# A change to a kernel

A Trainium2 kernel in raw Bass. Each change is traced through the code before it is run; then its result is given, and at the end why.

## The inputs

From the reference program:

~~~python
D_MODEL = 1024
BATCH = 1
SEQ = 512
DEPTH = 4
N_MIXERS = 3
N_A_LAYERS = (DEPTH + 2) // 3
N_B_LAYERS = (DEPTH + 1) // 3
N_C_LAYERS = DEPTH // 3
HEAD_DIM = 64
EPS = 1e-6
A_GROUPS = ((128, 1), (512, 4), (2048, 16))
A_N_GROUPS = len(A_GROUPS)
A_HEADS = 8
A_BLOCK = 128
A_IN = 3 * A_N_GROUPS * A_HEADS * HEAD_DIM
A_OUT = A_HEADS * HEAD_DIM
B_HEADS = 16
B_KV_HEADS = 4
B_IDX_HEADS = 8
B_IDX_DIM = 64
B_TOPK_MAX = 256
B_BLOCK = 128
B_SPLITS = (B_HEADS * HEAD_DIM, B_KV_HEADS * HEAD_DIM, B_KV_HEADS * HEAD_DIM,
            B_IDX_HEADS * B_IDX_DIM, B_IDX_DIM, B_IDX_HEADS)
B_IN = sum(B_SPLITS)
B_OUT = B_HEADS * HEAD_DIM
C_HEADS = 8
C_KDIM = 128
C_VDIM = 128
C_CONV = 4
C_CHUNK = 64
C_CONV_CH = 2 * C_HEADS * C_KDIM + C_HEADS * C_VDIM
C_SPLITS = (C_CONV_CH, C_HEADS * C_VDIM, C_HEADS, C_HEADS)
C_IN = sum(C_SPLITS)
C_OUT = C_HEADS * C_VDIM
D_FF = 4 * D_MODEL
NUM_BUCKETS = 32
MAX_DISTANCE = 2048
A_BIAS_COLS = A_N_GROUPS * A_HEADS
def setup_inputs(seed: int = 0) -> dict:
    key = jax.random.key(seed)
    ks = jax.random.split(key, 21)
    def nrm(k, shape, scale):
        return jax.random.normal(k, shape, jnp.float32) * scale
    def gain(k, shape):
        return 1.0 + 0.05 * jax.random.normal(k, shape, jnp.float32)
    dt = jnp.exp(jax.random.uniform(ks[20], (N_C_LAYERS, C_HEADS), jnp.float32, math.log(1e-3), math.log(1e-1)))
    return {
        'x': nrm(ks[0], (BATCH, SEQ, D_MODEL), 1.0),
        'rel_bias': nrm(ks[1], (NUM_BUCKETS, N_BIAS_COLS), 0.5),
        'norm_mix': gain(ks[2], (DEPTH, D_MODEL)),
        'norm_mlp': gain(ks[3], (DEPTH, D_MODEL)),
        'mlp_w1': nrm(ks[4], (DEPTH, D_MODEL, D_FF), D_MODEL ** -0.5),
        'mlp_w2': nrm(ks[5], (DEPTH, D_FF, D_MODEL), D_FF ** -0.5),
        'a_w_in': nrm(ks[6], (N_A_LAYERS, D_MODEL, A_IN), D_MODEL ** -0.5),
        'a_q_gain': gain(ks[7], (N_A_LAYERS, HEAD_DIM)),
        'a_k_gain': gain(ks[8], (N_A_LAYERS, HEAD_DIM)),
        'a_w_out': nrm(ks[9], (N_A_LAYERS, A_OUT, D_MODEL), A_OUT ** -0.5),
        'b_w_in': nrm(ks[10], (N_B_LAYERS, D_MODEL, B_IN), D_MODEL ** -0.5),
        'b_q_gain': gain(ks[11], (N_B_LAYERS, HEAD_DIM)),
        'b_k_gain': gain(ks[12], (N_B_LAYERS, HEAD_DIM)),
        'b_w_out': nrm(ks[13], (N_B_LAYERS, B_OUT, D_MODEL), B_OUT ** -0.5),
        'c_w_in': nrm(ks[14], (N_C_LAYERS, D_MODEL, C_IN), D_MODEL ** -0.5),
        'c_conv_w': nrm(ks[15], (N_C_LAYERS, C_CONV, C_CONV_CH), C_CONV ** -0.5),
        'c_a_log': jnp.log(jax.random.uniform(ks[16], (N_C_LAYERS, C_HEADS), jnp.float32, 1.0, 16.0)),
        'c_dt_bias': jnp.log(jnp.expm1(dt)),
        'c_o_gain': gain(ks[17], (N_C_LAYERS, C_VDIM)),
        'c_w_out': nrm(ks[18], (N_C_LAYERS, C_OUT, D_MODEL), C_OUT ** -0.5),
    }
def setup_inputs(seed=0):
    import zlib
    import numpy as np
    out = dict(_drawn_inputs(seed))
    spreads = {}
    factors = {'a_q_gain': 4.203, 'a_k_gain': 4.045, 'b_q_gain': 8.0, 'b_k_gain': 8.0, 'c_o_gain': 3.905}
    for name, (base, spread) in spreads.items():
        noise = np.random.default_rng([zlib.crc32(name.encode()), seed]).standard_normal(out[name].shape)
        drawn = base * np.exp(spread * noise) if base else spread * noise
        out[name] = __import__('jax').numpy.asarray(drawn.astype(out[name].dtype))
    for name, factor in factors.items():
        out[name] = (out[name] * factor).astype(out[name].dtype)
    return out
~~~

## The kernel

This version passes the check below. Parts that the changes do not touch are left out, as marked.

~~~python
import math
from contextlib import ExitStack
import concourse.bass as bass
import numpy as np
from concourse import mybir
F32 = mybir.dt.float32
F32R = mybir.dt.float32r
ALU = mybir.AluOpType
ACT = mybir.ActivationFunctionType
AX = mybir.AxisListType
P = 128
TOK = 512
NB = TOK // P
DM = 1024
CT = DM // P
DEPTH = 4
FF = 4 * DM
QUARTERS = FF // DM
CW = 256
EPS = 1e-6
HD = 64
A_HEADS, A_GROUPS = 8, ((128, 1), (512, 4), (2048, 16))
A_PAIRS = A_HEADS // 2
B_HEADS, B_KV, B_IDX = 16, 4, 8
TOPK = 128
C_HEADS = 8
BUCKETS = 32
BIAS_COLS = len(A_GROUPS) * A_HEADS + B_HEADS
MASKED = -1.0e30
TAKEN = -3.0e38
RW_B = TOK + P
A_NEAR, A_FAR, RW = RW_B, RW_B + 384, RW_B + 640
# ... lines 33 to 50 left out
NPARAM = G_CONV + 4 * 3 * C_HEADS
M_ID, M_ONES, M_HALVES = 0, 1, 2
M_CAUSAL, M_DECAY, M_PAST, M_LEVEL = 3, 4, 5, 6
# ... lines 54 to 59 stand in the diff
    for i in range(DEPTH):
        kind = KINDS[i]
        if kind == 0:
# ... lines 63 to 77 left out
def trunk(nc, x_in, rel_bias, params, c_gates, masks, bucket_rows, bias_mask, mlp_w1, mlp_w2,
          a_w_in, a_w_out, b_w_in, b_w_out, c_w_in, c_w_out, out, layers=range(DEPTH)):
    CHUNKS = [c for c in plan() if c[1] in layers]
# ... lines 81 to 90 left out
    def added(li, mlp):
        mixers = [CT if KINDS[i] == 2 else 2 * CT for i in layers]
        return CT * (1 + li * QUARTERS) + sum(mixers[:li + mlp])
    with ExitStack() as ctx:
        def sb(name, shape, dt=F32):
            return ctx.enter_context(nc.sbuf_tensor(name, shape, dt))
        def sem(name):
            return ctx.enter_context(nc.semaphore(name))
        x = sb("x", [P, CT, TOK])
        h_hi, h_lo = sb("h_hi", [P, CT, TOK], F32R), sb("h_lo", [P, CT, TOK], F32R)
# ... lines 101 to 104 left out
        par = sb("par", [P, NPARAM])
        com = sb("com", [P, COMMON_MASKS, P])
        halves_r = sb("halves_r", [P, P], F32R)
        eps_col, eps2_col, eps2p_col = (sb(name, [P, 1]) for name in ("eps_col", "eps2_col", "eps2p_col"))
        ident, ones, halves, causal = (com[:, k, :] for k in range(COMMON_MASKS))
        sq = [sb(f"sq{k}", [P, TOK])[:] for k in range(2)]
        ss, rs, em = (sb(name, [P, TOK])[:] for name in ("ss", "rs", "em"))
# ... lines 112 to 115 left out
        def part(n):
            a = arena[:, taken[0]:taken[0] + n]
            taken[0] += n
            assert taken[0] <= ARENA, taken[0]
            return a
# ... lines 121 to 123 left out
        relu_t = [part(TOK) for _ in range(2)]
        gsq = [part(TOK) for _ in range(2)]
        x_tok = part(NB * DM).rearrange("p (b n) -> p b n", b=NB)
        bias_rows = part(RW)
# ... lines 128 to 140 stand in the diff
        ln_done, rs_done = sem("ln_done"), sem("rs_done")
        hh_done, hl_done = sem("hh_done"), sem("hl_done")
        relu_done, gsq_done = sem("relu_done"), sem("gsq_done")
# ... lines 144 to 149 left out
        bias_mm, bias_added, bias_saved = sem("bias_mm"), sem("bias_added"), sem("bias_saved")
# ... lines 151 to 155 left out
        y_done = sem("y_done")
        yh_done, yl_done = sem("yh_done"), sem("yl_done")
        iw_turned, iw_ready = sem("iw_turned"), sem("iw_ready")
# ... lines 159 to 165 stand in the diff
        aln_done, alse_done, adelta_done = sem("aln_done"), sem("alse_done"), sem("adelta_done")
        aclamp_done, aexp_done, amix_step = sem("aclamp_done"), sem("aexp_done"), sem("amix_step")
        ay_done = sem("ay_done")
# ... lines 169 to 291 left out
        def norm_gain(m):
            return (G_MIX if m % 2 == 0 else G_MLP) + CT * layers[m // 2]
# ... lines 294 to 315 left out
        def b_masked(u):
            f, z, _ = b_unit(u)
# ... lines 318 to 324 left out
        def b_ended(i, s):
            lo, hi = b_fill(s)
# ... lines 327 to 349 left out
        def a_ended(i, G):
            lo, hi = a_share(G)
            return [x for j, x in enumerate(a_tiles(i)) if lo < 24 * j + 24 <= hi] if G >= 0 else []
# ... lines 353 to 357 left out
            return m.rearrange("p (j r) -> p r j", r=NB)
        def tanh_index(h, k):
# ... lines 360 to 365 stand in the diff
            def load(n, dst, src):
                sp.dma_start(dst, src).then_inc(raw_loaded[n % 2], 16)
            def rows(w, c0, cols, kt=CT, r0=0):
                return w[r0:r0 + kt * P, c0:c0 + cols].rearrange("(k p) n -> p k n", p=P)
            def chunk(n):
                stage, i, k, kt, _ = CHUNKS[n]
                r = raw[n % 2]
                wide = r.rearrange("p k n -> p (k n)").rearrange("p (k n) -> p k n", n=DM)
                if n >= 2:
                    sp.wait_ge(w_lo_done, n - 1)
# ... lines 376 to 385 left out
                elif stage == "bo":
                    z, c0 = k // 2, TOK * (k % 2)
                    for s in range(2):
                        r0 = (8 * z + 4 * s) * HD
                        src = b_w_out[0][r0:r0 + 4 * HD, c0:c0 + TOK].rearrange("(t p) n -> p t n", p=HD)
# ... lines 391 to 420 left out
            def mlp_chunks(i, n0, q):
                c_up = [sp.snap(q * DM + k * CW) for k in range(4)]
                r_down = c_up[0]
                free = [sp.snap(q * 8 + (n0 + k - 1)) for k in range(8)]
                for k in range(8):
                    if k < 4:
                        src = mlp_w1[i][:, bass.ds(c_up[k], CW)]
                    else:
                        src = mlp_w2[i][bass.ds(r_down, DM), (k - 4) * CW:(k - 3) * CW]
# ... lines 430 to 449 stand in the diff
                value = n + 1 if value is None else value
                pool.wait_ge(w_hi_done, value)
                s = n % 2
                for c in range(lo, hi, 2):
# ... lines 454 to 459 stand in the diff
                if m + 2 < N:
                    split(m + 2)
            def qk_scale(kind, Q, dst):
                pool.wait_ge(qrs_done, Q + 1)
                nc.gpsimd.tensor_tensor(dst, dst, mem[kind]["rs"], ALU.mult).then_inc(qk_ready, 1)
# ... lines 465 to 473 left out
                def part(G):
                    for k, n, t in a_ended(i, G - 1):
                        qk_scale(0, a_q(i, k, n, t), a_qk_tile(k, t - tile0[n]))
# ... lines 477 to 499 left out
            def mixer_b(i):
                n0, Q = first_chunk["bkw", i], q_first[i]
                def masked(u):
# ... lines 503 to 508 left out
                    nc.gpsimd.tensor_tensor(btm[t % 2][:, :, 0:n], bbias[f % 2][:, :, TOK - n:TOK],
                                            score[b].unsqueeze(1).to_broadcast([P, 2, n]), ALU.add).then_inc(tm_done, 1)
                pool.wait_ge(copied, copy_first[i] + 1)
                pool.wait_ge(rs_done, 2 * list(layers).index(i) + 1)
# ... lines 513 to 551 left out
            nc.gpsimd.memset(eps_col[:], EPS).then_inc(scaled, 1)
            nc.gpsimd.memset(eps2_col[:], EPS * EPS).then_inc(scaled, 1)
            nc.gpsimd.memset(eps2p_col[:], EPS * EPS * P).then_inc(scaled, 1)
# ... lines 555 to 574 left out
        def _(act):
            def rounding(n, raw_v=None, lin_v=None):
# ... lines 577 to 582 left out
                nc.scalar.activation(w_hi[s][:], raw[s][:], ACT.Copy).then_inc(w_hi_done, 1)
# ... lines 584 to 586 left out
            def prepare(m, c, x0):
                act.wait_ge(x_added, x0 + c + 1)
                gain = norm_gain(m) + c
                nc.scalar.activation(h_hi[:, c, :], x[:, c, :], ACT.Copy, scale=par[:, gain:gain + 1]).then_inc(hh_done, 1)
                if c >= 2 and on_pe(m):
                    act.wait_ge(sq_summed, summed_before(m) + c - 1)
# ... lines 593 to 598 stand in the diff
                if attention:
                    nc.scalar.activation(em, stat_bank[:], ACT.Identity, bias=eps2_col[:], scale=EPS / DM)
                    cols = rs_col[:, 0:2 * NB if kind == 0 else NB]
                    ins = nc.scalar.activation(cols, bank[6][:, 0:2 * NB if kind == 0 else NB], ACT.Ln,
                                               bias=eps_col[:], scale=1.0 / DM)
                if kind != 0:
                    ins = nc.scalar.activation(rs, stat_bank[:], ACT.Ln, bias=eps_col[:], scale=1.0 / DM)
                ins.then_inc(ln_done, 1)
                act.wait_ge(ln_done, m + 1)
                if attention:
                    ins = nc.scalar.activation(cols, cols, ACT.Exp, scale=-0.5)
                if kind != 0:
                    ins = nc.scalar.activation(rs, rs, ACT.Exp, scale=-0.5)
                ins.then_inc(rs_done, 1)
# ... lines 613 to 620 left out
            def hidden(j, g):
# ... lines 622 to 624 left out
                nc.scalar.activation(gsq[j % 2], relu_t[j % 2], ACT.Square).then_inc(gsq_done, 1)
                act.wait_ge(gsq_done, g[j + 1])
                nc.scalar.activation(g_hi[:, j, :], gsq[j % 2], ACT.Copy).then_inc(gh_done, 1)
            def mlp(li, i, m):
                n = first_chunk["mlp", i]
                T, G, X = tile0[n], 8 * QUARTERS * li, added(li, True)
# ... lines 631 to 643 left out
                G, X, n = G + 8 * q, X + 8 * q, n + 8 * q
# ... lines 645 to 649 left out
            def copy_tile(t, dst, src, **kw):
                act.wait_ge(lin_done, t + 1)
                nc.scalar.activation(dst, src, ACT.Copy, **kw).then_inc(copied, 1)
# ... lines 653 to 656 left out
            def qk_tile(kind, t, Q, dst, gain, query):
# ... lines 658 to 670 left out
                nc.scalar.activation(blocks(dst), src, ACT.Copy, scale=par[:, gain:gain + 1]).then_inc(q_evac, 1)
            def values(t, c, dst, far=False):
# ... lines 673 to 678 left out
                ins.then_inc(copied, 1)
            def sq_high(Q):
# ... lines 681 to 683 left out
                nc.scalar.activation(sq_parts(Q)[0], mem[0]["sq"][0], ACT.Copy).then_inc(qhi_done, 1)
            def qk_rms(kind, Q):
# ... lines 686 to 689 left out
                nc.scalar.activation(r, stat_bank[:], ACT.Ln, scale=1.0 / HD).then_inc(qln_done, 1)
                act.wait_ge(qln_done, Q + 1)
                nc.scalar.activation(r, r, ACT.Exp, scale=-0.5).then_inc(qrs_done, 1)
            def load_pair_bias(i, f):
                F = first_pair[i] + f
                if F >= 2:
                    act.wait_ge(al_done, 16 * (F - 1))
                for half in range(2):
                    for row, off, n, c in ((0, 0, 2 * P, A_NEAR), (1, 2 * P, P, A_FAR), (2, 3 * P, P, A_FAR)):
                        src = bass.AP(bias_dram.tensor, (row * A_HEADS + 2 * f + half) * RW + c, [[1, P], [1, n]])
                        nc.scalar.dma_start(abias[f % 2][:, half, off:off + n], src).then_inc(abias_loaded[f % 2], 16)
            def mixer_a(li, i):
# ... lines 702 to 710 left out
                def group_values(g):
                    n = chunk_at["av", i, 2 * g + 1]
                    for b in range(NB):
                        act.wait_ge(lin_done, tile0[n] + b // 2 + 1)
                        r = b + (NB if g else 0)
                        nc.scalar.activation(av[:, b, TOK * g:TOK * g + TOK], bank[2 + b][:], ACT.Copy,
                                             scale=rs_col[:, r:r + 1]).then_inc(copied, 1)
                def part(G):
                    for k, n, t in a_ended(i, G - 1):
                        qk_rms(0, a_q(i, k, n, t))
                    for x in a_ended(i, G):
                        qk(*x)
                        ended(*x)
                def probs(u):
                    f, c = u // A_PAIR_UNITS, 2 * (u % A_PAIR_UNITS)
                    for half in range(2):
                        act.wait_ge(al_done, 2 * (U0 + u) + half + 1)
                        t = al[u % 4][:, half, 0:P * a_blocks(u)]
                        nc.scalar.activation(t, t, ACT.Exp, bias=a_stat(f, 0)[:, c + half:c + half + 1], scale=-1.0,
                                             accum_out=a_stat(f, 1)[:, c + half:c + half + 1]).then_inc(ap_done, 1)
# ... lines 731 to 739 stand in the diff
                        qk_rms(0, Q + k - 1)
                    sq_high(Q + k)
# ... lines 742 to 747 left out
                for s in range(A_UNITS + 6):
# ... lines 749 to 755 left out
                    if 2 <= s < A_UNITS + 2 and s - 2 >= 3 * A_PAIR_UNITS:
# ... lines 757 to 759 left out
                        nc.scalar.activation(apt[u % 3], bank[4 + u % 2][:], ACT.Copy).then_inc(at_copied, 1)
                    if z == 2 and f:
                        act.wait_ge(aclamp_done, F0 + f)
                        nc.scalar.activation(asg, adl, ACT.Exp, scale=-1.0).then_inc(aexp_done, 1)
# ... lines 764 to 766 left out
                        nc.scalar.activation(asg, asg, ACT.Exp, scale=-1.0).then_inc(aexp_done, 1)
                    part(2 * s)
                    part(2 * s + 1)
                    if z == 4 and f:
                        act.wait_ge(ay_done, F0 + f)
                        nc.scalar.activation(g_hi[:, f - 1, :], o_near[(f - 1) % 2], ACT.Copy).then_inc(yh_done, 1)
                round_ahead(chunk_at["ao", i, 0])
            def mixer_b(li, i):
                n0, Q = first_chunk["bkw", i], q_first[i]
                t0 = tile0[n0]
                def load_bias(f):
                    if f >= 2:
                        act.wait_ge(l_done, 8 * (f - 1))
                    for half in range(2):
                        row = 3 * A_HEADS + 8 * (f // 4) + f % 4 + 4 * half
                        src = bass.AP(bias_dram.tensor, row * RW, [[1, P], [1, TOK]])
                        nc.scalar.dma_start(bbias[f % 2][:, half, :], src).then_inc(bbias_loaded[f % 2], 16)
                def index_relu(p):
# ... lines 785 to 788 left out
                    nc.scalar.activation(brelu[p % 6][:, 0:n], bank[2 + p % 2][:, 0:n], ACT.Relu,
                                         scale=HD ** -0.5).then_inc(idx_relu, 1)
# ... lines 791 to 868 left out
            def mixer_c(li, i):
# ... lines 870 to 913 left out
                def output_squares(h):
                    act.wait_ge(o_done, h + 1)
                    nc.scalar.activation(csq[0], bank[2][:], ACT.Square).then_inc(osq_done, 1)
                def output_norm(h):
                    act.wait_ge(osum_done, h + 1)
                    nc.scalar.activation(ors, sum_bank(h)[:], ACT.Ln, bias=eps2p_col[:], scale=1.0 / P).then_inc(oln_done, 1)
                    act.wait_ge(oln_done, h + 1)
                    nc.scalar.activation(ors, ors, ACT.Exp, scale=-0.5).then_inc(ors_done, 1)
                def high(h):
                    act.wait_ge(y32_done, h + 1)
                    nc.scalar.activation(g_hi[:, h, :], on, ACT.Copy).then_inc(yh_done, 1)
# ... lines 925 to 927 left out
                for h in range(C_HEADS):
# ... lines 929 to 938 left out
                    nc.scalar.activation(Tm, bk4(2), ACT.Copy).then_inc(t_init, 1)
                    if nxt:
                        c_tanh(i, [(h + 1, 1)])
                    for k in range(1, LEVELS):
                        act.wait_ge(w_done, 6 * h + k)
                        nc.scalar.activation(Wm, bk4(3), ACT.Copy).then_inc(w_copied, 1)
# ... lines 945 to 963 left out
                    nc.scalar.activation(wt, bk4(wt_bank(h)), ACT.Copy, scale=-1.0).then_inc(wt_copied, 1)
# ... lines 965 to 970 left out
                    if c == 1:
                        act.preload_act_table_set("natural_log_exp_and_others")
# ... lines 973 to 996 stand in the diff
                n0 = out_chunk(i)
# ... lines 998 to 1023 stand in the diff
                        if not on_pe(m):
                            sum_square(m, c - 1)
            def hidden(t, g):
                for j in range(8):
# ... lines 1028 to 1030 left out
                    nc.vector.scalar_tensor_tensor(relu_t[j % 2], lin_bank[j % 2][:], 0.0, rs, ALU.max,
                                                   ALU.mult).then_inc(relu_done, 1)
                    dve.wait_ge(gh_done, g[j + 1])
                    nc.vector.tensor_tensor(g_lo[:, j, :], gsq[j % 2], g_hi[:, j, :].bitcast(F32),
                                            ALU.subtract).then_inc(gl_done, 1)
            def mlp(li, i, m):
                T, G, X = tile0[first_chunk["mlp", i]], 8 * QUARTERS * li, added(li, True)
                dve.wait_ge(rs_done, 2 * li + 2)
                with dve.Fori(0, QUARTERS - 1) as q:
# ... lines 1040 to 1042 left out
                    for c in range(CT):
                        dve.wait_ge(lin_done, t[8 + c + 1])
                        nc.vector.tensor_tensor(x[:, c, :], x[:, c, :], lin_bank[c % 2][:], ALU.add).then_inc(x_added, 1)
# ... lines 1046 to 1049 left out
            def add_eps(kind, Q, query):
                sqs, blocks, e = mem[kind]["sq"], lambda m: m, em
                sq_ = sqs[Q % len(sqs)]
                if kind == 0:
                    what, far = query
                    blocks, e = by_block, by_class(em) if far else by_block(em)
                    if what == "query":
                        e = e[:, :, ::-1]
                elif query:
                    blocks, e = by_block, reversed_blocks(em)
                dve.wait_ge(qsq_raw, Q + 1)
                nc.vector.tensor_tensor(blocks(sq_), blocks(sq_), e, ALU.add).then_inc(qsq_done, 1)
            def sq_low(Q):
                hi, lo = sq_parts(Q)
                dve.wait_ge(qhi_done, opening[Q] + 1)
                nc.vector.tensor_tensor(lo, mem[0]["sq"][0], hi.bitcast(F32), ALU.subtract).then_inc(qlo_done, 1)
# ... lines 1066 to 1117 left out
                def part(G):
                    for k, n, t in a_ended(i, G):
                        add_eps(0, a_q(i, k, n, t), ("query" if t == tile0[n] else "key", k % 3 > 0))
# ... lines 1121 to 1310 left out
            def mixer_c(li, i):
# ... lines 1312 to 1366 left out
                for h in range(C_HEADS):
# ... lines 1368 to 1374 left out
                    ins.then_inc(age_done, 1)
# ... lines 1376 to 1430 left out
                for c in range(NB - 1):
                    state_step(LAST, c)
                    if c == 0:
# ... lines 1434 to 1465 stand in the diff
                s, j = n % 2, t - tile0[n]
                b = lin_bank[t % 2]
                a_hi, a_lo = acts
                steps = []
                if tok is None or tok == "quad":
                    cols = slice(P * j, P * j + P)
                    first = 0 if tok is None else kt * (CHUNKS[n][2] // 2)
                    for c in range(kt):
                        for w, a in ((w_hi, a_hi), (w_hi, a_lo), (w_lo, a_hi)):
                            if tok == "quad":
                                lhsT = w[s][:].rearrange("p k n -> p (k n)")[:, TOK * c + P * j:TOK * c + P * j + P]
                            else:
                                lhsT = w[s][:, c, cols]
                            steps.append((b[:], lhsT, a[:, first + c, :], first + c, len(steps) == 0,
                                          len(steps) == 3 * kt - 1))
                else:
                    for tb in (2 * j, 2 * j + 1):
                        for c in range(kt):
                            for z, (w, a) in enumerate(((w_hi, a_hi), (w_hi, a_lo), (w_lo, a_hi))):
                                lhsT = a[:, c, P * tb:P * tb + P]
# ... lines 1486 to 1492 stand in the diff
                for k in range(lo, hi):
# ... lines 1494 to 1499 stand in the diff
            H = (h_hi, h_lo)
            def norm(m, columns=False):
                pe.wait_ge(ss_added, ss_before(m) + 7)
                mm = nc.tensor.matmul(stat_bank[:], ones, ss, start=True, stop=True)
                if columns:
                    for b in range(2 * NB if columns == "classes" else NB):
                        cols = ss[:, P * b:P * b + P] if b < NB else by_class(ss)[:, b - NB, :]
                        mm = nc.tensor.matmul(bank[6][:, b:b + 1], cols, ones[:, 0:1], start=True, stop=True)
                mm.then_inc(norm_sum, 1)
            def out_ahead(i, j, lo, hi):
# ... lines 1510 to 1513 left out
            def square_sum(m, c):
                pe.wait_ge(sq_done, 8 * m + c + 1)
                mm = nc.tensor.matmul(stat_bank[:], ones, sq[c % 2], start=c == 0, stop=c == CT - 1)
                mm.then_inc(sq_summed if c < CT - 1 else norm_sum, 1)
            def joined(i, j, pairs, lo, hi):
# ... lines 1519 to 1521 left out
                if lo == 0:
                    pe.wait_ge(w_lo_done, n0 + 1)
                    pe.wait_ge(*evac[t - 2])
                for k in range(lo, hi):
                    f, z = pairs[k // 3], k % 3
                    if f >= 2 and z == 0:
                        pe.wait_ge(w_lo_done, n0 + 2)
# ... lines 1529 to 1536 left out
            def out_proj(li, i):
# ... lines 1538 to 1551 left out
                for k in range(4):
                    for j in range(2):
                        lo = 24 * (kt - 1) // kt if k == 0 else 0
                        product(n0 + k, tile0[n0 + k] + j, (g_hi, g_lo), kt, lo, 24, yl_done, y_first[i], None)
            def mlp_quarter(n, v_h, v_lo, v_x, v_relu, v_g, beside=None):
                for k in range(8):
                    s = (n + k) % 2
                    for j in range(2):
                        t = 2 * k + j
                        if j == 0:
                            pe.wait_ge(w_lo_done, v_lo[k])
                        if t < 2:
                            pe.wait_ge(x_added, v_x[t - 1])
                        elif t < 10:
                            pe.wait_ge(relu_done, v_relu[t - 1])
                        else:
                            pe.wait_ge(x_added, v_x[t - 9])
                        a_hi, a_lo = (h_hi, h_lo) if k < 4 else (g_hi, g_lo)
                        for c in range(CT):
                            if k == 0 and j == 0:
                                pe.wait_ge(hl_done, v_h + c + 1)
                            if k == 4 and j == 0:
                                pe.wait_ge(gl_done, v_g[c + 1])
                            for z, (w, a) in enumerate(((w_hi, a_hi), (w_hi, a_lo), (w_lo, a_hi))):
# ... lines 1576 to 1600 stand in the diff
                if Q:
                    pe.wait_ge(qln_done, Q)
                if spread[0]:
                    pe.wait_ge(aclamp_done, spread[0])
                summed[0] = Q + 1
                if Q in opening:
                    hi, lo = sq_parts(Q)
                    nc.tensor.matmul(stat_bank[:], halves_r[:], hi, start=True, stop=False)
                    nc.tensor.matmul(stat_bank[:], halves_r[:], lo, start=False, stop=True).then_inc(ssq_done, 1)
                    return
                sqs = mem[kind]["sq"]
                nc.tensor.matmul(stat_bank[:], halves, sqs[Q % len(sqs)], start=True, stop=True).then_inc(ssq_done, 1)
            def mixer_a(li, i):
# ... lines 1614 to 1620 stand in the diff
                            sum_qk(0, Q + 5)
                        pe.wait_ge(w_lo_done, n + 1)
                        s = n % 2
                        quads = [w[s][:].rearrange("p k n -> p (k n)").rearrange("p (k n) -> p k n", n=TOK)
                                 for w in (w_hi, w_lo)]
                        for b in range(NB):
                            if g and half == 0:
                                pe.wait_ge(copied, copy_first[i] + 4 * (g - 1) + b + 1)
                            for c in range(4):
                                for z, (w, a) in enumerate(((0, h_hi), (0, h_lo), (1, h_hi))):
# ... lines 1631 to 1636 left out
                def fill(G):
                    lo, hi = a_share(G)
# ... lines 1639 to 1644 left out
                def scores(u):
# ... lines 1646 to 1660 left out
                    else:
                        cols = slice(P * (z - NB), P * (z - NB) + P)
# ... lines 1663 to 1696 left out
                def difference(f):
# ... lines 1698 to 1700 left out
                    for z in range(A_PAIR_UNITS):
                        for half in range(2):
# ... lines 1703 to 1705 left out
                            mm = nc.tensor.matmul(out, lse[:, c:c + 1].to_broadcast([P, HD]), ident[:, ::-1], start=z == 0,
                                                  stop=z == A_PAIR_UNITS - 1)
                    mm.then_inc(adelta_done, 1)
                    spread[0] = F0 + f + 1
                for k in range(6):
                    n = chunk_at["aqk", i, k // 2]
# ... lines 1712 to 1720 stand in the diff
                for s in range(A_UNITS + 4):
                    f, z = divmod(s, A_PAIR_UNITS)
                    if 3 <= s < A_UNITS + 3:
# ... lines 1724 to 1730 left out
                    for j, lo, hi in A_EARLY.get(s, ()):
                        joined(i, j, (0, 1, 2), lo, hi)
# ... lines 1733 to 1836 left out
            def mixer_c(li, i):
# ... lines 1838 to 2008 left out
                for c in range(NB):
                    if c:
                        from_state(LAST, c)
                    if c < 3:
                        fill(C_HEADS, 15 + c, 16 + c)
# ... lines 2014 to 2046 stand in the diff
    part = np.log(d / np.float32(exact)) / np.float32(math.log(2048 / exact)) * np.float32(BUCKETS - exact)
    large = np.minimum(exact + part.astype(np.int32), BUCKETS - 1)
    return np.where(dist < exact, dist, large)
def constants():
    r, c = np.arange(P)[:, None], np.arange(P)[None, :]
    masks = np.zeros((NMASK, P, P), np.float32)
    masks[M_ID] = r == c
    masks[M_ONES] = 1.0
    masks[M_HALVES] = r // HD == c // HD
    masks[M_CAUSAL] = np.where(c > P - 1 - r, MASKED, 0.0)
    masks[M_DECAY] = np.where(r > c, MASKED, 0.0)
    masks[M_PAST] = r <= c
# ... lines 2059 to 2075 left out
def layout(inputs):
    masks, bucket_rows, bias_mask = constants()
    params = np.concatenate([
# ... lines 2079 to 2102 left out
~~~

## The check

Each version is built for the chip and then run in the instruction-level simulator with its race detector on. The run must end, and the outputs must be finite and agree with the reference within bounds. A version can fail by a data race, a semaphore race, a deadlock, NaN or inf, wrong values, a read of memory that it has not written, or a refusal by the build. The simulator fills memory that was never written with NaN and refuses most reads of bytes that still belong to an earlier tile.

## Change 1, to the kernel above

~~~diff
--- before.py
+++ after.py
@@ -54,6 +54,7 @@
 LEVELS = 7
 NMASK = M_LEVEL + LEVELS
 COMMON_MASKS = 4
+OUT_PARTS = ((0, 4), (4, 6), (6, 8))
 KINDS = (0, 1, 2, 0)
 def plan():
     chunks = []
@@ -128,13 +129,16 @@
         rb_in = part(BIAS_COLS)
         bucket_sb = part(RW)
         bmask_sb = part(RW)
+        first_sq = relu_t + gsq + [part(TOK) for _ in range(4)]
         bank = [ctx.enter_context(nc.psum_tensor(f"bank{k}", [P, TOK], F32)) for k in range(8)]
         lin_bank = bank[0:2]
         stat_bank = bank[7]
         bias_dram = nc.dram_tensor("bias_scratch", [BIAS_COLS, RW], F32, kind="Internal").ap()
         raw_loaded = [sem(f"raw_loaded{s}") for s in range(2)]
         w_hi_done, w_lo_done, lin_done = sem("w_hi_done"), sem("w_lo_done"), sem("lin_done")
-        const_loaded, x_loaded = sem("const_loaded"), sem("x_loaded")
+        par_loaded, com_loaded, bias_in_loaded = sem("par_loaded"), sem("com_loaded"), sem("bias_in_loaded")
+        x_loaded = [sem(f"x_loaded{s}") for s in range(2)]
+        w_lo_first = sem("w_lo_first")
         x_turned, x_added = sem("x_turned"), sem("x_added")
         sq_done, ss_added, norm_sum = sem("sq_done"), sem("ss_added"), sem("norm_sum")
         sq_summed = sem("sq_summed")
@@ -159,7 +163,8 @@
         idx_done, idx_relu, idx_acc = sem("idx_done"), sem("idx_relu"), sem("idx_acc")
         topk_step, mask_ready, tm_done = sem("topk_step"), sem("mask_ready"), sem("tm_done")
         scaled = sem("scaled")
-        out_turned, out_copied, out_saved = sem("out_turned"), sem("out_copied"), sem("out_saved")
+        out_turned, out_copied = sem("out_turned"), [sem(f"out_copied{e}") for e in range(2)]
+        out_saved = sem("out_saved")
         as_done, al_done, ap_done, ar_done = sem("as_done"), sem("al_done"), sem("ap_done"), sem("ar_done")
         an_done, at_turned, at_copied = sem("an_done"), sem("at_turned"), sem("at_copied")
         apv_done, ao_done = sem("apv_done"), sem("ao_done")
@@ -360,6 +365,15 @@
             if k == 3:
                 return min(4 * h + 9, 24 + h)
             return k + (3 * h if h < 2 else 4 * h - 2)
+        def out_bank(k, b):
+            return bank[2 + b] if k == 0 else bank[(6, 7, 2, 3)[b]]
+        def copy_out(engine, e, k, b, a, z):
+            engine.wait_ge(out_turned, k + 1)
+            src, dst = out_bank(k, b)[:, P * (a % 4):P * (a % 4 + z - a)], x_tok[:, b, P * a:P * z]
+            if e:
+                nc.scalar.activation(dst, src, ACT.Copy).then_inc(out_copied[e], 1)
+            else:
+                nc.vector.tensor_copy(dst, src).then_inc(out_copied[e], 1)
         block = ctx.enter_context(nc.Block())
         @block.sync
         def _(sp):
@@ -430,20 +444,30 @@
                     src = src.rearrange("(k p) n -> p k n", p=P)
                     sp.wait_ge(w_lo_done, free[k])
                     load(n0 + k, raw[(n0 + k) % 2][:], src)
-            sp.dma_start(com[:], masks[0:COMMON_MASKS * P, :].rearrange("(k p) n -> p k n", p=P)).then_inc(const_loaded, 16)
-            for b in range(NB):
-                sp.dma_start(x_tok[:, b, :], x_in[b * P:(b + 1) * P, :]).then_inc(x_loaded, 16)
+            sp.dma_start(com[:, 0, :], masks[0:P, :]).then_inc(x_loaded[0], 16)
+            for s in range(2):
+                cols = slice(TOK * s, TOK * s + TOK)
+                sp.dma_start(x_tok[:, :, cols], x_in[:, cols].rearrange("(b p) n -> p b n", p=P)).then_inc(x_loaded[s], 16)
             for i in layers:
                 n = min(first_chunk[s, j] for s, j in first_chunk if j == i)
                 n_mlp = first_chunk["mlp", i]
                 for k in range(n, n_mlp):
+                    if k == 1:
+                        rest = masks[P:COMMON_MASKS * P, :].rearrange("(k p) n -> p k n", p=P)
+                        sp.dma_start(com[:, 1:, :], rest).then_inc(com_loaded, 16)
+                    if k == 2:
+                        sp.dma_start(bucket_sb[0:BUCKETS, :], bucket_rows).then_inc(bias_in_loaded, 16)
+                        sp.dma_start(rb_in[0:BUCKETS, :], rel_bias).then_inc(bias_in_loaded, 16)
+                        sp.dma_start(bmask_sb[0:BIAS_COLS, :], bias_mask).then_inc(bias_in_loaded, 16)
                     chunk(k)
                 with sp.Fori(0, QUARTERS) as q:
                     mlp_chunks(i, n_mlp, q)
-            for b in range(NB):
-                sp.wait_ge(out_copied, 2 * b + 2)
-                sp.dma_start(out[b * P:(b + 1) * P, :], x_tok[:, b, :]).then_inc(out_saved, 16)
-            sp.wait_ge(out_saved, 16 * NB)
+            blocks = out.rearrange("(b p) n -> p b n", p=P)
+            for k, (a, z) in enumerate(OUT_PARTS):
+                for e in range(2):
+                    sp.wait_ge(out_copied[e], 2 * k + 2)
+                    sp.dma_start(blocks[:, e::2, a * P:z * P], x_tok[:, e::2, a * P:z * P]).then_inc(out_saved, 16)
+            sp.wait_ge(out_saved, 32 * len(OUT_PARTS))
         @block.gpsimd
         def _(pool):
             def split(n, value=None, lo=0, hi=CT):
@@ -454,6 +478,8 @@
                     k = slice(c, c + 2)
                     ins = nc.gpsimd.tensor_tensor(w_lo[s][:, k, :], raw[s][:, k, :], w_hi[s][:, k, :].bitcast(F32),
                                                   ALU.subtract)
+                    if n == 0 and c + 2 < CT:
+                        ins.then_inc(w_lo_first, 1)
                 if hi == CT:
                     ins.then_inc(w_lo_done, 1)
             def split_ahead(m):
@@ -593,6 +619,12 @@
                 elif c >= 2:
                     act.wait_ge(ss_added, ss_before(m) + max(1, c - 2))
                 nc.scalar.activation(sq[c % 2], x[:, c, :], ACT.Square).then_inc(sq_done, 1)
+            def high_x(c):
+                act.wait_ge(x_added, c + 1)
+                gain = norm_gain(0) + c
+                nc.scalar.activation(h_hi[:, c, :], x[:, c, :], ACT.Copy, scale=par[:, gain:gain + 1]).then_inc(hh_done, 1)
+            def square_x(c):
+                nc.scalar.activation(first_sq[c], x[:, c, :], ACT.Square).then_inc(sq_done, 1)
             def norm(m, kind):
                 act.wait_ge(norm_sum, m + 1)
                 attention = kind in (0, 1)
@@ -731,9 +763,16 @@
                 def logs(f):
                     act.wait_ge(ap_done, 2 * (U0 + 8 * f + 8))
                     nc.scalar.activation(a_stat(f, 3), a_stat(f, 1), ACT.Ln).then_inc(aln_done, 1)
-                load_pair_bias(i, 0)
+                if li:
+                    load_pair_bias(i, 0)
+                else:
+                    act.wait_ge(bias_added, 1)
+                    nc.scalar.dma_start(bias_dram, bias_rows[0:BIAS_COLS, :]).then_inc(bias_saved, 16)
                 act.wait_ge(rs_done, 2 * li + 1)
                 for k in range(6):
+                    if li == 0 and k == 2:
+                        act.wait_ge(bias_saved, 16)
+                        load_pair_bias(i, 0)
                     n = chunk_at["aqk", i, k // 2]
                     qk(k // 2, n, tile0[n] + k % 2)
                     if k:
@@ -973,24 +1012,23 @@
                 output_squares(LAST)
                 output_norm(LAST)
                 high(LAST)
-            act.dma_start(par[:], params).then_inc(const_loaded, 16)
-            act.dma_start(bucket_sb[0:BUCKETS, :], bucket_rows).then_inc(const_loaded, 16)
-            act.dma_start(rb_in[0:BUCKETS, :], rel_bias).then_inc(const_loaded, 16)
-            act.dma_start(bmask_sb[0:BIAS_COLS, :], bias_mask).then_inc(const_loaded, 16)
+            act.dma_start(par[:], params).then_inc(par_loaded, 16)
             act.preload_act_table_set("natural_log_exp_and_others")
-            act.wait_ge(const_loaded, 80)
-            nc.scalar.activation(halves_r[:], halves, ACT.Copy)
+            act.wait_ge(par_loaded, 16)
             nc.scalar.activation(par[:, G_AQ:G_AQ + 2], par[:, G_AQ:G_AQ + 2], ACT.Copy, scale=-HD ** -0.5).then_inc(scaled, 1)
             nc.scalar.activation(par[:, G_BQ:G_BQ + 1], par[:, G_BQ:G_BQ + 1], ACT.Copy, scale=-HD ** -0.5).then_inc(scaled, 1)
             nc.scalar.activation(par[:, G_CONV:NPARAM], par[:, G_CONV:NPARAM], ACT.Copy, scale=0.5).then_inc(scaled, 1)
             act.wait_ge(scaled, 6)
-            act.wait_ge(bias_added, 1)
-            nc.scalar.dma_start(bias_dram, bias_rows[0:BIAS_COLS, :]).then_inc(bias_saved, 16)
             for c in range(CT):
-                prepare(0, c, 0)
+                high_x(c)
+                if 1 <= c <= 3:
+                    square_x(c - 1)
                 if c in (3, 7):
                     rounding(c // 4)
-            act.wait_ge(bias_saved, 16)
+            for c in range(3, CT):
+                square_x(c)
+            act.wait_ge(com_loaded, 16)
+            nc.scalar.activation(halves_r[:], halves, ACT.Copy).then_inc(scaled, 1)
             for li, i in enumerate(layers):
                 norm(2 * li, KINDS[i])
                 (mixer_a, mixer_b, mixer_c)[KINDS[i]](li, i)
@@ -998,26 +1036,35 @@
                 residual(n0, added(li, True) - CT, 2 * li + 1)
                 norm(2 * li + 1, None)
                 mlp(li, i, 2 * li + 2 if li + 1 < len(layers) else None)
+            for k, (a, z) in enumerate(OUT_PARTS):
+                for b in (1, 3):
+                    copy_out(act, 1, k, b, a, z)
         @block.vector
         def _(dve):
-            def sum_square(m, c):
+            def sum_square(m, c, squares=None):
                 if c == 0:
                     return
+                squares = [sq[k % 2] for k in range(CT)] if squares is None else squares
                 dve.wait_ge(sq_done, 8 * m + c + 1)
                 if c >= 2:
                     dve.wait_ge(ss_added, ss_before(m) + c - 1)
-                nc.vector.tensor_tensor(ss, sq[0] if c == 1 else ss, sq[c % 2], ALU.add).then_inc(ss_added, 1)
+                nc.vector.tensor_tensor(ss, squares[0] if c == 1 else ss, squares[c], ALU.add).then_inc(ss_added, 1)
             def low_x(m, c):
                 gain = norm_gain(m) + c
                 dve.wait_ge(hh_done, 8 * m + c + 1)
                 nc.vector.scalar_tensor_tensor(h_lo[:, c, :], x[:, c, :], par[:, gain:gain + 1],
                                                h_hi[:, c, :].bitcast(F32), ALU.mult, ALU.subtract).then_inc(hl_done, 1)
+            def copies_out(k):
+                for b in (0, 2):
+                    copy_out(dve, 0, k, b, *OUT_PARTS[k])
             def residual(t0, x0, m):
                 for c in range(CT + 1):
                     if c < CT:
                         dve.wait_ge(lin_done, t0 + c + 1)
                         nc.vector.tensor_tensor(x[:, c, :], x[:, c, :], lin_bank[(t0 + c) % 2][:],
                                                 ALU.add).then_inc(x_added, 1)
+                    if m is None and c in (5, 6):
+                        copies_out(c - 5)
                     if m is not None and c:
                         dve.wait_ge(x_added, x0 + c)
                         low_x(m, c - 1)
@@ -1434,32 +1481,28 @@
                         silu(LAST, 3)
                 output(LAST)
                 low(LAST)
+            for c in range(CT + 2):
+                if c < CT:
+                    dve.wait_ge(x_turned, c + 1)
+                    nc.vector.tensor_copy(x[:, c, :], bank[2 + c % 4][:]).then_inc(x_added, 1)
+                if c >= 2:
+                    dve.wait_ge(x_added, c - 1)
+                    low_x(0, c - 2)
+            for c in range(1, CT):
+                sum_square(0, c, first_sq)
+            dve.wait_ge(bias_in_loaded, 48)
             dve.wait_ge(bias_mm, 1)
             for k in range(3):
                 a, z = TOK * k, min(RW, TOK * k + TOK)
-                ins = nc.vector.tensor_tensor(bias_rows[0:BIAS_COLS, a:z], bank[(2, 3, 6)[k]][0:BIAS_COLS, 0:z - a],
+                ins = nc.vector.tensor_tensor(bias_rows[0:BIAS_COLS, a:z], bank[2 + k][0:BIAS_COLS, 0:z - a],
                                               bmask_sb[0:BIAS_COLS, a:z], ALU.add)
             ins.then_inc(bias_added, 1)
-            for c in range(CT):
-                dve.wait_ge(x_turned, c + 1)
-                nc.vector.tensor_copy(x[:, c, :], bank[4 + c % 2][:]).then_inc(x_added, 1)
-                if c:
-                    dve.wait_ge(x_added, c)
-                    low_x(0, c - 1)
-                    sum_square(0, c - 1)
-            dve.wait_ge(x_added, CT)
-            low_x(0, CT - 1)
-            sum_square(0, CT - 1)
             for li, i in enumerate(layers):
                 (mixer_a, mixer_b, mixer_c)[KINDS[i]](li, i)
                 n0 = out_chunk(i)
                 residual(tile0[n0], added(li, True) - CT, 2 * li + 1)
                 mlp(li, i, 2 * li + 2 if li + 1 < len(layers) else None)
-            for b in range(NB):
-                for half in range(2):
-                    k = 2 * b + half
-                    dve.wait_ge(out_turned, k + 1)
-                    nc.vector.tensor_copy(x_tok[:, b, half * 512:half * 512 + 512], bank[4 + k % 2][:]).then_inc(out_copied, 1)
+            copies_out(2)
         @block.tensor
         def _(pe):
             def product(n, t, acts, kt, lo, hi, act_sem, act0, tok):
@@ -1486,7 +1529,7 @@
                                 steps.append((b[:, CW * (tb % 2):CW * (tb % 2) + CW], lhsT,
                                               w[s][:, c, :], c, c + z == 0, c == kt - 1 and z == 2))
                 lo, hi = lo * len(steps) // 24, hi * len(steps) // 24
-                if lo == 0:
+                if lo == 0 and t > 0:
                     pe.wait_ge(w_lo_done, n + 1)
                     if t >= 2 and evac[t - 2][0] is not None:
                         pe.wait_ge(*evac[t - 2])
@@ -1494,6 +1537,8 @@
                     o, lhsT, rhs, c, start, stop = steps[k]
                     if act_sem is not None and (k == 0 or steps[k - 1][3] < c) :
                         pe.wait_ge(act_sem, act0 + c + 1)
+                    if t == 0 and k % 6 == 0:
+                        pe.wait_ge(w_lo_first, c // 2 + 1) if c < CT - 2 else pe.wait_ge(w_lo_done, 1)
                     mm = nc.tensor.matmul(o, lhsT, rhs, start=start, stop=stop)
                 if hi == len(steps):
                     mm.then_inc(lin_done, 2 if CHUNKS[n][0] == "cab" else 1)
@@ -1576,25 +1621,58 @@
                                 mm = nc.tensor.matmul(lin_bank[j][:], w[s][:, c, P * j:P * j + P], a[:, c, :],
                                                       start=c + z == 0, stop=c == CT - 1 and z == 2)
                         mm.then_inc(lin_done, 1)
-                        if t == 0 and beside is not None:
-                            beside()
+                        if beside is not None:
+                            beside(t)
             def mlp_norm(li, i):
                 if KINDS[i] == 0:
                     square_sum(2 * li + 1, CT - 2)
                     square_sum(2 * li + 1, CT - 1)
                 else:
                     norm(2 * li + 1)
+            def turn_out(c):
+                for b in range(NB):
+                    mm = nc.tensor.transpose(out_bank(c // 4, b)[:, P * (c % 4):P * (c % 4) + P],
+                                             x[:, c, P * b:P * b + P], ident)
+                if c + 1 in [z for _, z in OUT_PARTS]:
+                    mm.then_inc(out_turned, 1)
+            def out_beside(t):
+                X = added(len(layers), False) - CT
+                if t == 12:
+                    pe.wait_ge(x_added, X + 3)
+                    for c in range(3):
+                        turn_out(c)
+                if t == 13:
+                    pe.wait_ge(x_added, X + 4)
+                    turn_out(3)
+                if t == 14:
+                    pe.wait_ge(out_copied[0], 2)
+                    pe.wait_ge(out_copied[1], 2)
+                    pe.wait_ge(x_added, X + 6)
+                    turn_out(4)
+                    turn_out(5)
+                if t == 15:
+                    for c in (6, 7):
+                        pe.wait_ge(x_added, X + c + 1)
+                        turn_out(c)
             def mlp(li, i):
                 n = first_chunk["mlp", i]
                 G, X = 8 * QUARTERS * li, added(li, True)
                 v_g = {k: G + k for k in range(1, 9)}
+                def norm_beside(t):
+                    if t == 0:
+                        mlp_norm(li, i)
                 mlp_quarter(n, 8 * (2 * li + 1), [n + k + 1 for k in range(8)], {k: X + k for k in range(-1, 7)}, v_g, v_g,
-                            lambda: mlp_norm(li, i))
-                with pe.Fori(1, QUARTERS) as q:
+                            norm_beside)
+                looped = QUARTERS - (li + 1 == len(layers))
+                with pe.Fori(1, looped) as q:
                     v_lo = [pe.snap(q * 8 + (n + k + 1)) for k in range(8)]
                     v_x = {k: pe.snap(q * 8 + (X + k)) for k in range(-1, 7)}
                     v_g = {k: pe.snap(q * 8 + (G + k)) for k in range(1, 9)}
                     mlp_quarter(n, 8 * (2 * li + 1), v_lo, v_x, v_g, v_g)
+                for q in range(looped, QUARTERS):
+                    v_g = {k: q * 8 + G + k for k in range(1, 9)}
+                    mlp_quarter(n, 8 * (2 * li + 1), [q * 8 + n + k + 1 for k in range(8)],
+                                {k: q * 8 + X + k for k in range(-1, 7)}, v_g, v_g, out_beside)
             spread, summed = [0], [0]
             def sum_qk(kind, Q):
                 pe.wait_ge(qlo_done, opening[Q] + 1) if Q in opening else pe.wait_ge(qsq_done, Q + 1)
@@ -1614,7 +1692,17 @@
                 U0, F0, Q, Y = first_a[i], first_pair[i], q_first[i], y_first[i]
                 def tile(n, t, lo, hi, act_sem=None):
                     product(n, t, H, CT, lo, hi, act_sem, 16 * li, None)
+                def bias_table():
+                    pe.wait_ge(bias_in_loaded, 48)
+                    pe.wait_ge(x_added, CT)
+                    for k in range(3):
+                        a, z = TOK * k, min(RW, TOK * k + TOK)
+                        mm = nc.tensor.matmul(bank[2 + k][0:BIAS_COLS, 0:z - a], rb_in[0:BUCKETS, :],
+                                              bucket_sb[0:BUCKETS, a:z], start=True, stop=True)
+                    mm.then_inc(bias_mm, 1)
                 def values(g):
+                    if g == 0 and li == 0:
+                        pe.wait_ge(bias_added, 1)
                     for half in range(2):
                         n = chunk_at["av", i, 2 * g + half]
                         if g == 0 and half == 1:
@@ -1712,9 +1800,15 @@
                     t = tile0[n] + k % 2
                     if k == 0:
                         tile(n, t, 0, 24, hl_done)
-                        norm(2 * li, "classes")
+                        if li:
+                            norm(2 * li, "classes")
                         continue
                     tile(n, t, 0, 24)
+                    if li == 0 and k == 1:
+                        bias_table()
+                        pe.wait_ge(com_loaded, 16)
+                        norm(0, "classes")
+                        pe.wait_ge(scaled, 7)
                     sum_qk(0, Q + k - 1)
                 for g in range(3):
                     values(g)
@@ -2014,33 +2108,19 @@
                     to_state(LAST, c)
                 output_sum(LAST)
                 fill(C_HEADS, 18, 21)
-            pe.wait_ge(const_loaded, 80)
-            for k in range(3):
-                a, z = TOK * k, min(RW, TOK * k + TOK)
-                mm = nc.tensor.matmul(bank[(2, 3, 6)[k]][0:BIAS_COLS, 0:z - a], rb_in[0:BUCKETS, :], bucket_sb[0:BUCKETS, a:z],
-                                      start=True, stop=True)
-            mm.then_inc(bias_mm, 1)
-            pe.wait_ge(x_loaded, 16 * NB)
             for c in range(CT):
-                if c >= 2:
-                    pe.wait_ge(x_added, c - 1)
+                if c == 0:
+                    pe.wait_ge(x_loaded[0], 32)
+                if c >= 4:
+                    pe.wait_ge(x_loaded[1], 16)
+                    pe.wait_ge(x_added, c - 3)
                 for b in range(NB):
-                    mm = nc.tensor.transpose(bank[4 + c % 2][:, P * b:P * b + P], x_tok[:, b, P * c:P * c + P], ident)
+                    mm = nc.tensor.transpose(bank[2 + c % 4][:, P * b:P * b + P], x_tok[:, b, P * c:P * c + P], ident)
                 mm.then_inc(x_turned, 1)
             for li, i in enumerate(layers):
                 (mixer_a, mixer_b, mixer_c)[KINDS[i]](li, i)
                 out_proj(li, i)
                 mlp(li, i)
-            pe.wait_ge(x_added, added(len(layers), False))
-            for b in range(NB):
-                for half in range(2):
-                    k = 2 * b + half
-                    if k >= 2:
-                        pe.wait_ge(out_copied, k - 1)
-                    for c in range(4):
-                        mm = nc.tensor.transpose(bank[4 + k % 2][:, P * c:P * c + P],
-                                                 x[:, 4 * half + c, P * b:P * b + P], ident)
-                    mm.then_inc(out_turned, 1)
 def t5_bucket(dist):
     exact = BUCKETS // 2
     d = np.maximum(dist, 1).astype(np.float32)
~~~

### Trace

1. Inventory, in diff order.
- `OUT_PARTS` is added. `first_sq` holds eight [P,512] buffers: `relu_t`, `gsq` and four new arena parts.
- `const_loaded` splits into `par_loaded`, `com_loaded`, `bias_in_loaded`, with `x_loaded[0:2]` and `w_lo_first` beside it. `out_copied` becomes two semaphores.
- `out_bank` and `copy_out` use banks 2-5 for part 0 and 6, 7, 2, 3 for parts 1 and 2.
- SP loads in a new order and stores six output pieces.
- Pool increments `w_lo_first`.
- ACT gains `high_x` and `square_x`, a later bias store and pair load, a later `halves_r`, and output copies.
- DVE gains start copies from banks 2-5, squares from `first_sq`, bias from banks 2-4, and output copies in the last residual.
- PE gains finer waits at t=0, `bias_table` in mixer A, `turn_out` beside the last quarter, and a shorter Fori.

2. Start loads. `com[:,0]` and the first half of `x_tok` both add 16 to `x_loaded[0]`, and PE waits for 32, the whole total. The second half adds 16 to `x_loaded[1]`, and PE waits for 16 from c=4. The three bias DMAs total 48, and both PE and DVE wait for 48. No partial total of shared DMA increments is used, which is the hazard the Trainium skill's DMA page describes.

3. Start banks. c=0..3 fill banks 2..5. c=4 reuses bank 2 after `x_added` 1, and c=7 reuses bank 5 after 4. DVE copies c and then makes low part c-2 after `x_added` c-1: at c=2 it waits for 1, at c=9 for 8. `x[:, c]` is therefore complete before either half is made.

4. Could ACT and DVE block each other? DVE at c=2 needs `hh_done` 1, and ACT's `high_x(0)` needs `x_added` 1. ACT at c=3 needs raw chunk 0, which SP loads with no wait. At c=7 it needs chunk 1, also with no wait. SP's chunk 2 needs `w_lo_done` 1 from Pool after `w_hi_done` 1. No cycle appears.

5. Squares. ACT does 0,1,2 inside the loop and 3..7 after it, so `sq_done` reaches 8. DVE sums c=1 from `squares[0]` and `squares[1]`, and c=7 ends at `ss_added` 7, which PE's `norm(0)` waits for. Each square has its own buffer, so overwriting one early is impossible. ACT's later mixer writes follow `norm_sum`, hence all these reads.

6. First product. Steps are 3c+z, so waits fall at k=0,6,12 for `w_lo_first` 1,2,3, and at k=18 (c=6) for `w_lo_done` 1. Pool increments `w_lo_first` at c=0,2,4 and `w_lo_done` at the end. Each wait covers the two slices used, and t=1 waits for the full count.

7. Bias and norm order. PE does tiles 0 and 1, then `bias_table` after `bias_in_loaded` 48 and `x_added` 8. Widths 512,512,256 fit banks 2,3,4. DVE has by then all squares to sum, which need ACT only, and then meets `bias_mm`. PE's `norm(0)` follows `com_loaded` 16, so `ones` exists. ACT writes `halves_r` before its norm, raising `scaled` from 6 to 7, and PE waits for 7 before `sum_qk`. `values(0)` waits for `bias_added` before reusing the banks. No wait depends on itself. Tile 2 waits on the evacuation of tile 0, which ACT reaches once `norm_sum` and `bias_added` are in.

8. Do `qk` tiles 0 and 1 overwrite `bias_rows` while its store runs? ACT starts the store after `bias_added`, and waits for `bias_saved` 16 only at k=2. Whether those destinations alias `bias_rows` lies in omitted arena lines. The printed lines show no overlap. The DRAM read in `load_pair_bias` follows the wait, so that side is ordered.

9. Arena growth: four parts of 2 KiB per partition under the ARENA assertion. The total cannot be formed from the printed lines.

10. End loop counts. `added(3, True)+24` equals `added(4, False)-8`, so X is the count before the last quarter. `looped` is 3: Fori runs q=1,2 and Python runs q=3. `v_x` and `v_lo` keep their formulas.

11. Last quarter, by hand. After t=12 PE waits for X+3 and turns 0,1,2. After t=13 it waits for X+4, turns 3, and sets `out_turned` 1. DVE adds c=5 and copies part 0, while ACT, finished with hidden work, copies blocks 1 and 3. t=15 needs only six additions. After t=14 PE waits for both `out_copied` at 2 and X+6, turns 4 and 5, and sets 2. DVE has added c=5 before its copies, so this proceeds. DVE adds c=6, copies part 1 on `out_turned` 2, then adds c=7 after t=15. PE waits for X+7 and X+8 and sets 3. No hang.

12. Bank sharing. Part 1 reads columns 0:256 of banks 6,7,2,3; `turn_out(6)` writes 256:384 of the same banks after X+7, and X+7 precedes DVE's part-1 copies. Can they meet? The bytes are disjoint, yet the Trainium skill's PSUM page says one bank and quadrant accessed together collides even at disjoint columns. No semaphore orders these copies before `turn_out(6)`. Between them PE issues all 24 matmuls of tile 15, each 512 columns, about 5 µs at 216 ns each, while two 256-column copies take under 1 µs per engine. `turn_out(7)` waits for X+8, which DVE issues after its copies, but ACT's are not tied to that. Overlap in time is improbable; a bank-level ordering detector could still object.

13. Output stores. SP waits 2,4,6 on each `out_copied`, each raised by one engine only, and the final 96 equals six DMAs. Sources keep dim 0 as partitions, and `x_tok` slices of different parts are disjoint.

14. Weighing: counts, values and progress all close. The riskiest new access is `turn_out(6)` sharing banks with part-1 copies, separated by disjoint columns and tile 15's matmuls rather than a wait. The next is the `bias_rows` store over hidden aliases. The forecast is a pass, with a data race as the main alternative.

Verdict before the run: it passes the check (chance of passing: 62 in 100).

### Result

The version failed with a data race.

~~~text
PsumBankConflict: PSUM bank conflict (core 0): PE WRITE(bank6) and the earlier DVE READ(bank6) both use PSUM bank 6, partitions 0-31, and nothing orders them: the earlier instruction is DVE instruction #1882 and engine PE is only synchronized with DVE instructions through #1881.
Prior Instruction I-8515 : DVE TensorCopy wait:S[out_turned]>=2 out=[dt.float32@arena_set+2560:[[20840, 128], [1, 256]]] in=[dt.float32@bank6_set:[[512, 128], [1, 256]]]  update:S[out_copied0]++1
Current Instruction I-20734 :  PE Matmult wait:S[x_added]>=191 out=[dt.float32@bank6_set+256:[[512, 128], [1, 128]]] in=[dt.float32@com_set:[[512, 128], [1, 128]], dt.float32@x_set+3072:[[4096, 128], [1, 128]]] start_tensor_calc=True stop_tensor_calc=True is_transpose=True tile_size=(128, 128) tile_position=(0, 0) 
~~~

## Trying a fix

Step 12 found it: PE's `turn_out(6)`, waiting only for `x_added` 191 (X is 184), writes bank6 while DVE #1882, a part-1 copy after `out_turned` 2, reads it. PE's sync ends at #1881. Before that write PE needs both `out_copied` counts at 4, covering banks 6, 7, 2, 3.

~~~diff
--- before.py
+++ after.py
@@ -1652,4 +1652,6 @@
                     turn_out(5)
                 if t == 15:
+                    pe.wait_ge(out_copied[0], 4)
+                    pe.wait_ge(out_copied[1], 4)
                     for c in (6, 7):
                         pe.wait_ge(x_added, X + c + 1)
~~~

Each engine makes two copies per part, so 4 means parts 0 and 1 are read out before `turn_out(6)`. No cycle arises: part-1 copies need `out_turned` 2, given after tile 14, and DVE's c=6 addition needs only tile 14. Increments 5 and 6 follow `out_turned` 3, hence these waits. The new waits take no space. The remaining risk is a later fault in the part-2 copies, the stores or the final values, which looks small. Chance of passing: 91 in 100.

The patched version passed the check.

The pass confirms that two waits at `t == 15` leave no order missing that the check can see, and that no hang follows; the patched version was not run on a chip. It cures the fault. It gives up the overlap of `turn_out(6)` with the part 1 copies. Giving part 2 banks 4 and 5, which part 0 has left by then, is another place to mend, not run: `out_bank` and the columns in `turn_out` and `copy_out` would change, and DVE and ACT would each have to read a bank of its own.

## Why change 1 failed

The Trainium skill's PSUM page keeps two engines apart by bank and 32-partition quadrant, disjoint columns included. Before the change, `pe.wait_ge(out_copied, k - 1)` held PE until the bank it reused was read out. On a chip a collision gives an error and mostly wrong reads, but only if the accesses coincide; tile 15's matmuls lie between, so whether a run is harmed is unclear.

The trace in hindsight. Step 12 reached the exact pair and wrote "No semaphore orders these copies before `turn_out(6)`". It then let the race go on a duration estimate, and step 14 ranked it below a pass. The assumption was that a likely gap in time counts as order. The check runs with a race detector, and the estimate also took for granted that DVE and ACT start their copies promptly.

The printed code showed the gap by contrast: at `t == 14` the reuse of banks 2 and 3 is guarded by `pe.wait_ge(out_copied[0], 2)` and `pe.wait_ge(out_copied[1], 2)`, while `t == 15` waits only on `x_added`.

Step 11 ran the same order of events correctly but asked only about hangs. Step 12 was right that `turn_out(7)` follows DVE's copies through X+8 and that ACT's are not tied to it. Step 8's concern about `bias_rows` is not what the message reports, and those lines are unchanged in the patched version.

To carry over. When a change writes columns of a PSUM bank while another engine may still be copying other columns of the same bank and quadrant, find what orders the write after those copies, such as a wait on an increment made by those copies, by a later compute instruction of the copying engine or by a drain of it (one on a trailing nop, with no wait on the copies or drain before it, is not a completion signal); an increment issued just before them, or an estimate of elapsed time, does not order the bank.
